# A change to a kernel

A Trainium2 kernel in raw Bass. Each change is traced through the code before it is run; then its result is given, and at the end why.

## The inputs

From the reference program:

~~~python
D_MODEL = 1024
BATCH = 1
SEQ = 1024
DEPTH = 1
DEC_BATCH = 8
DEC_SEQ = 1
PAST_LEN = 512
PAGE_SIZE = 128
R_HEADS = 4
R_DK = 128
R_DV = 256
R_CHUNK = 128
R_ROT_BASE = 10000.0
A_HEADS = 4
A_DQ = 64
A_DV = 2 * A_DQ
A_QBLOCK = 128
ROPE_THETA = 500000.0
ROT_DIM = A_DQ // 4
R_QK_W = R_HEADS * R_DK
R_V_W = R_HEADS * R_DV
A_QK_W = A_HEADS * 2 * A_DQ
A_V_W = A_HEADS * A_DV
_IN_SIZES = (R_QK_W, R_QK_W, R_V_W, A_QK_W, A_QK_W, A_V_W, D_MODEL, D_MODEL)
IN_COLS = sum(_IN_SIZES)
IN_SPLITS = tuple(int(s) for s in np.cumsum(_IN_SIZES)[:-1])
P_HEADS = 8
P_NKEYS = 128
P_NEXPERTS = P_NKEYS * P_NKEYS
P_DKEY = 256
P_TOPK = 16
P_TOKBLOCK = 128
NORM_EPS = 1e-6
SUBLN_EPS = 1e-5
kernel_name = 'retention_diffattn_peer_hybrid_step'
_drawn_inputs = setup_inputs
def setup_inputs(seed: int = 0) -> dict:
    key = jax.random.key(seed)
    ks = jax.random.split(key, 24)
    f32 = jnp.float32
    n_pages = PAST_LEN // PAGE_SIZE
    n_pool = (DEC_BATCH * n_pages * 5) // 4
    def nrm(k, shape, scale):
        return jax.random.normal(k, shape, f32) * scale
    def gain(k, shape):
        return 1.0 + 0.01 * jax.random.normal(k, shape, f32)
    page_table = jax.random.permutation(ks[5], n_pool)[:DEC_BATCH * n_pages].reshape(DEC_BATCH, n_pages).astype(jnp.int32)
    return {
        'x_prompt': nrm(ks[0], (BATCH, SEQ, D_MODEL), 1.0),
        'x_sample': nrm(ks[1], (DEC_BATCH, DEC_SEQ, D_MODEL), 1.0),
        'state_ret': nrm(ks[2], (DEPTH, DEC_BATCH, R_HEADS, R_DK, R_DV), 0.5),
        'cache_k': nrm(ks[3], (DEPTH, n_pool, PAGE_SIZE, A_HEADS, 2 * A_DQ), 1.0),
        'cache_v': nrm(ks[4], (DEPTH, n_pool, PAGE_SIZE, A_HEADS, A_DV), 1.0),
        'page_table': page_table,
        'g_mix': gain(ks[6], (DEPTH, D_MODEL)),
        'w_in': nrm(ks[7], (DEPTH, D_MODEL, IN_COLS), D_MODEL ** -0.5),
        'lam_q1': nrm(ks[8], (DEPTH, A_DQ), 0.1),
        'lam_k1': nrm(ks[9], (DEPTH, A_DQ), 0.1),
        'lam_q2': nrm(ks[10], (DEPTH, A_DQ), 0.1),
        'lam_k2': nrm(ks[11], (DEPTH, A_DQ), 0.1),
        'g_subln': gain(ks[12], (DEPTH, A_DV)),
        'w_br_ret': nrm(ks[13], (DEPTH, R_V_W, D_MODEL), R_V_W ** -0.5),
        'w_br_att': nrm(ks[14], (DEPTH, A_V_W, D_MODEL), A_V_W ** -0.5),
        'w_out': nrm(ks[15], (DEPTH, D_MODEL, D_MODEL), D_MODEL ** -0.5),
        'g_ffn': gain(ks[16], (DEPTH, D_MODEL)),
        'w_query': nrm(ks[17], (DEPTH, D_MODEL, P_HEADS * P_DKEY), D_MODEL ** -0.5),
        'sub_keys': nrm(ks[18], (DEPTH, P_HEADS, 2, P_NKEYS, P_DKEY // 2), (P_DKEY // 2) ** -0.5),
        'expert_u': nrm(ks[19], (DEPTH, P_NEXPERTS, D_MODEL), D_MODEL ** -0.5),
        'expert_v': nrm(ks[20], (DEPTH, P_NEXPERTS, D_MODEL), 0.5),
        'g_final': gain(ks[21], (D_MODEL,)),
    }
def setup_inputs(seed=0):
    import zlib
    import numpy as np
    out = dict(_drawn_inputs(seed))
    spreads = {}
    factors = {'lam_k1': 3.374, 'lam_q2': 3.456, 'g_subln': 65.031, 'g_final': 161.74, 'g_ffn': 18.113}
    for name, (base, spread) in spreads.items():
        noise = np.random.default_rng([zlib.crc32(name.encode()), seed]).standard_normal(out[name].shape)
        drawn = base * np.exp(spread * noise) if base else spread * noise
        out[name] = __import__('jax').numpy.asarray(drawn.astype(out[name].dtype))
    for name, factor in factors.items():
        out[name] = (out[name] * factor).astype(out[name].dtype)
    return out
~~~

## The kernel

This version passes the check below. Parts that the changes do not touch are left out, as marked.

~~~python
from contextlib import ExitStack
import numpy as np
import concourse.bass as bass
from concourse import mybir
from concourse.alu_op_type import AluOpType as ALU
F32 = mybir.dt.float32
F32R = mybir.dt.float32r
U32 = mybir.dt.uint32
I32 = mybir.dt.int32
ACT = mybir.ActivationFunctionType
AX_X = mybir.AxisListType.X
ds = bass.ds
P = 128
# ... lines 14 to 18 left out
NT = SEQ // P
TB = T // 3
BLOCKS = [(b * TB, (b + 1) * TB) for b in range(3)]
BANK = 512
RH, RDK, RDV = 4, 128, 256
AH, ADQ, ADV = 4, 64, 128
# ... lines 25 to 28 left out
PH, NK, TOPK = 8, 128, 16
# ... lines 30 to 34 left out
ONE = 1
GC = 4
TILES = [(t, t * P, P) for t in range(NT)] + [(NT, SEQ, NS)]
class Chain:
    def __init__(self, eng, sem, base=0):
        self.eng, self.sem, self.base, self.n = eng, sem, base, 0
    def __call__(self, ins):
        ins.then_inc(self.sem, 1)
        self.n += 1
        self.eng.wait_ge(self.sem, ONE + self.base + self.n)
# ... lines 45 to 48 left out
    def sem(self, name):
        self.sems.append(self.enter_context(self.nc.semaphore(name)))
        return self.sems[-1]
# ... lines 52 to 67 left out
        def sb(name, shape, dt=F32, ctx=top):
            return ctx.enter_context(nc.sbuf_tensor(name, shape, dt))
        def sem(name, ctx=top):
            return ctx.enter_context(nc.semaphore(name))
# ... lines 72 to 113 left out
def norm_rows(nc, name, ctx, ps, ident, zT, src, gain_cols, const_ready, consts, extra=None):
    def sb(n, shape):
        return ctx.enter_context(nc.sbuf_tensor(f"{name}_{n}", shape, F32))
    def sem(n):
        return ctx.sem(f"{name}_{n}")
# ... lines 119 to 139 left out
    def _(sp):
        consts(sp)
        def step(it, u, rows):
            sp.wait_ge(scaled[u], ONE + it)
            row = (2 * it + u) * P
            sp.dma_start(x[0:rows, u, :], src[ds(row, rows), :]).then_inc(loaded[u], 16)
        over_tiles(sp, step)
    @block.scalar
    def _(act):
        def step(it, u, rows):
            act.wait_ge(loaded[u], ONE + 16 * it + 16)
            nc.scalar.activation(junk[0:rows, :], x[0:rows, u, :], ACT.Square,
                                 accum_out=st[0:rows, u, 0:1]).then_inc(squared[u], 1)
            act.wait_ge(mean[u], ONE + it + 1)
            nc.scalar.activation(st[0:rows, u, 2:3], st[0:rows, u, 1:2], ACT.Sqrt).then_inc(root[u], 1)
        over_tiles(act, step)
    @block.vector
    def _(dve):
        def step(it, u, rows):
            dve.wait_ge(squared[u], ONE + it + 1)
            nc.vector.tensor_scalar(st[0:rows, u, 1:2], st[0:rows, u, 0:1], 1.0 / D, EPS,
                                    ALU.mult, ALU.add).then_inc(mean[u], 1)
            dve.wait_ge(root[u], ONE + it + 1)
            nc.vector.reciprocal(st[0:rows, u, 3:4], st[0:rows, u, 2:3]).then_inc(inverse[u], 1)
            dve.wait_ge(inverse[u], ONE + it + 1)
            dve.wait_ge(turned[u], ONE + it)
            nc.vector.tensor_scalar(z[0:rows, u, :], x[0:rows, u, :], st[0:rows, u, 3:4], None,
                                    ALU.mult).then_inc(scaled[u], 1)
            dve.wait_ge(turned[u], ONE + it + 1)
            col = (2 * it + u) * P
            nc.vector.tensor_tensor(
                zT[:, :, ds(col, rows)],
                ps[:, 2 * u:2 * u + 2, :].rearrange("p b (c r) -> p (b c) r", r=P)[:, :, 0:rows],
                gain_cols[:, :].unsqueeze(2).to_broadcast([P, KD, rows]), ALU.mult).then_inc(kept[u], 1)
        over_tiles(dve, step)
    @block.tensor
    def _(pe):
        pe.wait_ge(const_ready[0], ONE + const_ready[1])
        def step(it, u, rows):
            pe.wait_ge(scaled[u], ONE + it + 1)
            pe.wait_ge(kept[u], ONE + it)
            for c in range(KD):
                last = nc.tensor.transpose(ps[:, 2 * u + c // 4, (c % 4) * P:(c % 4) * P + rows],
                                           z[0:rows, u, c * P:(c + 1) * P], ident[0:rows, 0:rows])
            last.then_inc(turned[u], 1)
        over_tiles(pe, step)
def norm_phase(nc, a, ps, ident, zT, lam):
    with Scope(nc) as ctx:
# ... lines 188 to 200 left out
        def find_lambda(block):
            @block.vector
            def _(dve):
# ... lines 204 to 206 left out
                nc.vector.tensor_reduce(le[:, 0:2], lp[:, :, :], AX_X, ALU.add).then_inc(s_sum, 1)
# ... lines 208 to 212 left out
            def _(pool):
                pool.wait_ge(s_exp, ONE + 1)
                nc.gpsimd.tensor_tensor(le[:, 0:1], le[:, 2:3], le[:, 3:4], ALU.subtract).then_inc(s_exp, 1)
                pool.wait_ge(s_exp, ONE + 2)
                nc.gpsimd.tensor_scalar(lam[:, :], le[:, 0:1], LAM_INIT, None, ALU.add).then_inc(s_exp, 1)
# ... lines 218 to 225 left out
def retention_phase(nc, a, ps, ident, zT, rT, s_rqk, s_rv):
    with Scope(nc) as ctx:
        def sb(n, shape, dt=F32):
            return ctx.enter_context(nc.sbuf_tensor("ret_" + n, shape, dt))
        def sem(n):
            return ctx.sem("ret_" + n)
# ... lines 232 to 250 left out
        chain, rotated, k_dec_ready = sem("chain"), sem("rotated_ready"), sem("kd_ready")
# ... lines 252 to 260 left out
        NLINK = 5
# ... lines 262 to 275 left out
        def _(pool):
            def copy_tile(t):
                pool.wait_ge(v_ready, ONE + t)
                nc.gpsimd.tensor_copy(zc[:, :, :], zT[:, :, ds(t * P, P)]).then_inc(z_ready, 1)
# ... lines 280 to 345 left out
        def _(dve):
            def rotate(t, rows, out, base):
# ... lines 348 to 359 left out
                nc.vector.tensor_tensor(out[:, :, :, 1], u1, u2, ALU.add).then_inc(rotated, 1)
# ... lines 361 to 366 left out
            def chunk(t):
# ... lines 368 to 377 left out
                nc.vector.tensor_scalar(st[:, 1, :], st[:, 0, :], 1.0 / RDV, EPS, ALU.mult,
                                        ALU.add).then_inc(mean, 1)
# ... lines 380 to 400 left out
        def _(act):
# ... lines 402 to 405 left out
            def chunk(t):
                act.wait_ge(out_ready, ONE + t + 1)
                for h in range(RH):
                    if h:
                        act.wait_ge(sq_step, ONE + (RH - 1) * t + h)
                    ins = nc.scalar.activation(junk[:, :], ps[:, 4 + h // 2, (h % 2) * RDV:(h % 2 + 1) * RDV],
                                               ACT.Square, accum_out=st[:, 0, h:h + 1])
                    ins.then_inc(sq_step if h < RH - 1 else squares, 1)
# ... lines 414 to 429 left out
def attention_projection(nc, a, ps, ident, zT, QT, KT, VA, s_aqk, s_av):
    with Scope(nc) as ctx:
        def sb(n, shape, dt=F32):
            return ctx.enter_context(nc.sbuf_tensor("ap_" + n, shape, dt))
        def sem(n):
            return ctx.sem("ap_" + n)
# ... lines 436 to 447 left out
        def _(sp):
# ... lines 449 to 451 left out
            with sp.Fori(0, NT) as t:
                sp.wait_ge(rotated, ONE + t + 1)
                sp.dma_start(a["o_k_p"][ds(t * P, P), :], qk[:, NG // 2:, :]).then_inc(k_stored, 16)
# ... lines 455 to 462 left out
        def _(pool):
            with pool.Fori(0, NT) as t:
                pool.wait_ge(projected, ONE + t)
                nc.gpsimd.tensor_copy(zc[:, :, :], zT[:, :, ds(t * P, P)]).then_inc(z_ready, 1)
# ... lines 467 to 488 left out
        def _(dve):
            def rotate(t, rows, out, x):
# ... lines 491 to 502 left out
                nc.vector.tensor_tensor(out[:, :, 8:16], w[:, 2], w[:, 3], ALU.add).then_inc(rotated, 1)
# ... lines 504 to 524 left out
def attention_phase(nc, a, ps, ident, QT, KT, VA, aT, lam):
    with Scope(nc) as ctx:
        def sb(n, shape, dt=F32):
            return ctx.enter_context(nc.sbuf_tensor("at_" + n, shape, dt))
        def sem(n):
            return ctx.sem("at_" + n)
# ... lines 531 to 534 left out
        sm = sb("sums", [P, 2, 4])
# ... lines 536 to 541 left out
        chain, out_kept, mean, root = sem("chain"), sem("out_kept"), sem("mean"), sem("root")
# ... lines 543 to 597 left out
        def _(dve):
# ... lines 599 to 609 left out
            def combine(s):
# ... lines 611 to 617 left out
                nc.vector.scalar_tensor_tensor(out=p0, in0=p0, scalar=w[:, 2:3], in1=p1, op0=ALU.mult,
                                               op1=ALU.subtract).then_inc(combined, 1)
            def norm_tile(t):
# ... lines 621 to 623 left out
                nc.vector.tensor_scalar(st[:, 1, :], st[:, 0, :], 1.0 / ADV, SUB_EPS, ALU.mult,
                                        ALU.add).then_inc(mean, 1)
# ... lines 626 to 690 left out
def sample_phase(nc, a, ps, ident, s_rqk, s_rv, s_aqk, s_av, rT, aT, lam):
    J = NS * RH
    R = 2 * J
    with Scope(nc) as ctx:
        def sb(n, shape, dt=F32):
            return ctx.enter_context(nc.sbuf_tensor("sa_" + n, shape, dt))
        def sem(n):
            return ctx.sem("sa_" + n)
# ... lines 699 to 728 left out
        o2_ready, picked, o3_ready, a_mean, a_root, a_norm, a_turned, a_kept = (sem(n) for n in (
# ... lines 730 to 732 left out
        chain = sem("chain")
# ... lines 734 to 783 left out
        def _(pe):
# ... lines 785 to 818 left out
            for half in range(2):
                last = nc.tensor.transpose(ps[:, 7, half * J:(half + 1) * J], rn[:, half * P:(half + 1) * P],
# ... lines 821 to 823 left out
            for pg in range(NPAGE):
                last = nc.tensor.transpose(ps[:, 0, pg * R:(pg + 1) * R], pr[:, pg * PAGE:(pg + 1) * PAGE],
                                           ident[0:R, 0:R])
            last.then_inc(p_turned, 1)
            pe.wait_ge(self_ready, ONE + 1)
            nc.tensor.transpose(ps[0:NS, 1, 0:R], pn[:, :], ident[0:R, 0:R]).then_inc(self_turned, 1)
            pe.wait_ge(p_kept, ONE + 2)
            for b in range(NS):
                pe.wait_ge(v_in[b % 2], 16 * NPAGE * (b // 2 + 1))
                for pg in range(NPAGE):
                    last = nc.tensor.matmul(ps[0:R, 3, :], pz[:, pg, b * R:(b + 1) * R], vpg[:, b % 2, pg, :],
                                            start=(b == 0 and pg == 0), stop=False)
                last.then_inc(v_used, 1)
            nc.tensor.matmul(ps[0:R, 3, :], pnT[:, :], s_av[:, :], start=False, stop=True).then_inc(summed, 1)
            pe.wait_ge(o2_ready, ONE + 1)
            nc.tensor.matmul(ps[0:NS, 2, :], sel[:, 2:2 + NS], o2[:, :, :].rearrange("p h e -> p (h e)"),
                             start=True, stop=True).then_inc(picked, 1)
# ... lines 841 to 846 left out
        def _(dve):
            link = Chain(dve, chain)
# ... lines 849 to 860 left out
            for c in range(2):
                rows = slice(c * ADQ, (c + 1) * ADQ)
                nc.vector.tensor_copy(qb[rows, c:J * R:R + 2].rearrange("p (b h) -> p b h", b=NS),
# ... lines 864 to 866 left out
            for b in range(NS):
# ... lines 868 to 870 left out
                for h in range(RH):
                    j = b * RH + h
                    last = nc.vector.scalar_tensor_tensor(
                        out=state[:, j, :], in0=state[:, j, :], scalar=gamma[h],
                        in1=ps[:, 2 * (b % 2) + h // 2, (h % 2) * RDV:(h % 2 + 1) * RDV],
                        op0=ALU.mult, op1=ALU.add)
                last.then_inc(state_new, 1)
            dve.wait_ge(r_sq, ONE + 1)
            nc.vector.tensor_scalar(st[0:J, 1:2], st[0:J, 0:1], 1.0 / RDV, EPS, ALU.mult, ALU.add).then_inc(r_mean, 1)
# ... lines 880 to 883 left out
            nc.vector.tensor_copy(sc[:, 0:PAST], ps[0:R, 5, :])
            link(nc.vector.tensor_copy(sc[:, PAST:], ps[0:R, 6, 0:1]))
            link(nc.vector.tensor_reduce(st[:, 4:5], sc[:, :], AX_X, ALU.max))
            nc.vector.tensor_scalar(st[:, 5:6], st[:, 4:5], -SC, None, ALU.mult).then_inc(maxed, 1)
            dve.wait_ge(r_turned, ONE + 1)
            for half in range(2):
                last = nc.vector.tensor_copy(rT[:, half:KD:2, SEQ:T],
                                             ps[:, 7, half * J:(half + 1) * J].rearrange("p (b h) -> p h b", b=NS))
# ... lines 892 to 896 left out
            link(nc.vector.scalar_tensor_tensor(out=st[:, 4:5], in0=sel[:, 1:2], scalar=lam[0:R, 0:1],
                                                in1=sel[:, 0:1], op0=ALU.mult, op1=ALU.subtract))
            link(nc.vector.tensor_scalar(st[:, 5:6], st[:, 4:5], st[:, 7:8], -1.0, ALU.mult, ALU.mult))
            dve.wait_ge(p_turned, ONE + 1)
            for pg in range(NPAGE):
                last = nc.vector.tensor_copy(
                    pz[:, pg, :].rearrange("p (b w) -> p b w", b=NS)[:, :, 0:8],
                    ps[:, 0, pg * R:(pg + 1) * R].rearrange("p (b w) -> p b w", b=NS))
            last.then_inc(p_kept, 1)
            dve.wait_ge(self_turned, ONE + 1)
            nc.vector.tensor_copy(pnT[:, :], ps[0:NS, 1, 0:R]).then_inc(p_kept, 1)
            dve.wait_ge(summed, ONE + 1)
            nc.vector.scalar_tensor_tensor(
                out=o2[:, :, :], in0=ps[0:R, 3, :].rearrange("p (h e) -> p h e", h=AH), scalar=st[:, 5:6],
                in1=sel[:, 2 + NS:].unsqueeze(2).to_broadcast([R, AH, ADV]), op0=ALU.mult,
                op1=ALU.mult).then_inc(o2_ready, 1)
            dve.wait_ge(picked, ONE + 1)
            link(nc.vector.tensor_copy(o3[:, :, :], ps[0:NS, 2, :].rearrange("p (h e) -> p h e", h=AH)))
            link(nc.vector.tensor_tensor(osq[:, :, :], o3[:, :, :], o3[:, :, :], ALU.mult))
            link(nc.vector.tensor_reduce(ost[:, 0, :], osq[:, :, :], AX_X, ALU.add))
            nc.vector.tensor_scalar(ost[:, 1, :], ost[:, 0, :], 1.0 / ADV, SUB_EPS, ALU.mult, ALU.add).then_inc(a_mean, 1)
            dve.wait_ge(a_root, ONE + 1)
            link(nc.vector.reciprocal(ost[:, 3, :], ost[:, 2, :]))
            nc.vector.tensor_tensor(on[:, :, :], o3[:, :, :], ost[:, 3, :].unsqueeze(2).to_broadcast([NS, AH, ADV]),
# ... lines 921 to 924 left out
def merge_phase(nc, a, ps, zT, rT, aT, mT):
    NW = 2 * KD + KD + AH
    with Scope(nc) as ctx:
# ... lines 928 to 930 left out
        def sem(n):
            return ctx.sem("mg_" + n)
        w_in = [sem(f"w_loaded{u}") for u in range(2)]
        ready, gated, mult, merged = ([sem(f"{n}{s}") for s in range(2)] for n in
                                      ("products_ready", "gates_ready", "gated", "merged"))
# ... lines 936 to 938 left out
        def _(sp):
            def load(it, u):
                sp.dma_start(w[:, u, :, :], a["w_merge"][ds(2 * it + u, 1)].rearrange("o p k n -> p (o k) n")
# ... lines 942 to 944 left out
            with sp.Fori(1, KD // 2) as it:
# ... lines 946 to 950 left out
        def _(pe):
            with pe.Fori(0, KD // 2) as it:
                for k, (u, b) in enumerate(steps):
                    s, lo, hi = k % 2, *BLOCKS[b]
# ... lines 955 to 958 left out
                    for bank, x, cnt in ((0, zT, KD), (1, zT, KD), (2, rT, KD), (3, aT, AH)):
                        for c in range(cnt):
                            last = nc.tensor.matmul(ps[:, 4 * s + bank, 0:TB], w[:, u, n, :], x[:, c, lo:hi],
# ... lines 962 to 965 left out
        def _(act):
            with act.Fori(0, KD // 2) as it:
# ... lines 968 to 974 left out
        def _(dve):
            with dve.Fori(0, KD // 2) as it:
                for k, (u, b) in enumerate(steps):
                    s, lo, hi = k % 2, *BLOCKS[b]
# ... lines 979 to 983 left out
                    nc.vector.tensor_tensor(mT[:, ds(2 * it + u, 1), lo:hi], pd[:, s, 0:1, :], pd[:, s, 1:2, :],
                                            ALU.add).then_inc(merged[s], 1)
def residual_phase(nc, a, ps, mT, h_dram):
    with Scope(nc) as ctx:
# ... lines 988 to 991 left out
        def sem(n):
            return ctx.sem("rs_" + n)
# ... lines 994 to 996 left out
        def over_tiles(eng, step):
            with eng.Fori(0, NT // 2) as it:
                for u in range(2):
                    step(it, u, P)
            step(NT // 2, 0, NS)
        block = ctx.block()
        @block.sync
        def _(sp):
            sp.dma_start(w[:, :, :], a["w_out"]).then_inc(s_w, 16)
            def load(it, u, rows):
                sp.wait_ge(added[u], ONE + it)
                sp.dma_start(x[0:rows, u, :], a["x"][ds((2 * it + u) * P, rows), :]).then_inc(x_in[u], 16)
            over_tiles(sp, load)
        @block.scalar
        def _(act):
            def store(it, u, rows):
                act.wait_ge(added[u], ONE + it + 1)
                act.dma_start(h_dram[ds((2 * it + u) * P, rows), :], h[0:rows, u, :]).then_inc(out[u], 16)
# ... lines 1015 to 1018 left out
        def _(pool):
            def copy(it, u, rows):
                pool.wait_ge(ready[u], ONE + it)
                nc.gpsimd.tensor_copy(mc[:, u, :, 0:rows], mT[:, :, ds((2 * it + u) * P, rows)]).then_inc(m_in[u], 1)
# ... lines 1023 to 1036 left out
        def _(dve):
            def add(it, u, rows):
# ... lines 1039 to 1041 left out
                nc.vector.tensor_tensor(h[0:rows, u, :], x[0:rows, u, :],
                                        ps[0:rows, 2 * u:2 * u + 2, :].rearrange("p b n -> p (b n)"),
                                        ALU.add).then_inc(added[u], 1)
            over_tiles(dve, add)
def routing_phase(nc, a, ps, ident, z2T, gT, iT, jT):
    NTT = NT + 1
    with Scope(nc) as ctx:
        def sb(n, shape, dt=F32):
            return ctx.enter_context(nc.sbuf_tensor("rt_" + n, shape, dt))
        def sem(n):
            return ctx.sem("rt_" + n)
        wq = sb("wq", [P, 2, KD, P])
        sk = sb("sub_keys", [P, 2 * PH, NK])
        qT = sb("qT", [P, 2, T])
        sc, sc2 = sb("scores", [P, 2, NTT, NK]), sb("scores_rest", [P, NTT, NK])
# ... lines 1057 to 1069 stand in the diff
        s_sk = sem("sub_keys_loaded")
        w_in = [sem(f"wq_loaded{c}") for c in range(2)]
        q_ready, q_kept = [sem(f"q_ready{c}") for c in range(2)], [sem(f"q_kept{c}") for c in range(2)]
        s_ready, s_kept = sem("scores_ready"), sem("scores_kept")
# ... lines 1074 to 1084 stand in the diff
            sp.dma_start(sk[:, :, :], a["sub_keysT"]).then_inc(s_sk, 16)
            with sp.Fori(0, PH) as h:
                for c in range(2):
                    sp.wait_ge(q_ready[c], ONE + h)
                    sp.dma_start(wq[:, c, :, :], a["w_query"][ds(2 * h + c, 1)].rearrange("o p k n -> p (o k) n")
                                 ).then_inc(w_in[c], 16)
        @block.gpsimd
        def _(pool):
            for c in range(2):
                nc.gpsimd.memset(sc[:, c, NT, :], 0.0).then_inc(zeroed, 1)
# ... lines 1095 to 1100 stand in the diff
            with pe.Fori(0, PH) as h:
                for c in range(2):
                    pe.wait_ge(w_in[c], ONE + 16 * h + 16)
                    pe.wait_ge(q_kept[c], ONE + h)
                    for b, (lo, hi) in enumerate(BLOCKS):
                        for k in range(KD):
                            last = nc.tensor.matmul(ps[:, 3 * c + b, 0:TB], wq[:, c, k, :], z2T[:, k, lo:hi],
                                                    start=(k == 0), stop=(k == KD - 1))
                    last.then_inc(q_ready[c], 1)
                for c in range(2):
                    pe.wait_ge(q_kept[c], ONE + h + 1)
                    for n, (lo, hi) in enumerate(GROUPS):
# ... lines 1113 to 1115 left out
                        else:
                            pe.wait_ge(s_kept, ONE + 6 * h)
                        for t in range(lo, hi):
                            r = P if t < NT else NS
                            last = nc.tensor.matmul(ps[0:r, 6 + m % 2, (t - lo) * NK:(t - lo + 1) * NK],
                                                    qT[:, c, t * P:t * P + r],
                                                    sk[:, ds(2 * h + c, 1), :].rearrange("p o n -> p (o n)"),
                                                    start=True, stop=True)
# ... lines 1124 to 1130 stand in the diff
                last.then_inc(turned, 1)
                pe.wait_ge(kept, ONE + n + 1)
        @block.scalar
        def _(act):
            act.wait_ge(zeroed, ONE + 3)
            with act.Fori(0, PH) as h:
                for c in range(2):
                    act.wait_ge(q_ready[c], ONE + h + 1)
# ... lines 1139 to 1141 left out
                for c in range(2):
                    act.wait_ge(s_used[c], ONE + h)
                    for n, (lo, hi) in enumerate(GROUPS):
                        m = 3 * c + n
                        act.wait_ge(s_ready, ONE + 6 * h + m + 1)
                        parts = [(lo, hi, P)] if hi <= NT else [(lo, NT, P), (NT, hi, NS)]
                        for x, y, r in parts:
                            last = nc.scalar.activation(
                                sc[0:r, c, x:y, :],
                                ps[0:r, 6 + m % 2, (x - lo) * NK:(y - lo) * NK].rearrange("p (t n) -> p t n", n=NK),
                                ACT.Copy)
                        last.then_inc(s_kept, 1)
            act.wait_ge(shifted, ONE + 1)
            nc.scalar.activation(ex[:, :, :, :].rearrange("p t h k -> p (t h k)"),
                                 sub[:, :, :, :].rearrange("p t h k -> p (t h k)"), ACT.Exp).then_inc(exped, 1)
            for n, dst in enumerate((gT, iT, jT)):
                act.wait_ge(turned, ONE + n + 1)
                nc.scalar.activation(dst[:, :], ps[:, 0:3, :].rearrange("p b n -> p (b n)")[:, 0:T],
                                     ACT.Copy).then_inc(kept, 1)
# ... lines 1161 to 1173 stand in the diff
                    carry()
                    for t in range(NTT):
                        nc.vector.max_index(idx(t)[:, 0:8], val(t)[:, 0:8], src(t))
                        last = nc.vector.match_replace(rest(t), val(t)[:, 0:8], src(t), NEGBIG)
                    link(last)
                    carry()
                    for t in range(NTT):
                        last = nc.vector.max(val(t)[:, 8:16], rest(t))
                    link(last)
                    carry()
                    for t in range(NTT):
                        last = nc.vector.max_index(idx(t)[:, 8:16], val(t)[:, 8:16], rest(t))
                    return last
                for c in range(2):
                    dve.wait_ge(s_kept, ONE + 6 * h + 3 * c + 3)
                    carry()
# ... lines 1190 to 1218 stand in the diff
                                    ).then_inc(shifted, 1)
            dve.wait_ge(exped, ONE + 1)
            link(nc.vector.tensor_reduce(sm[:, 0, :].rearrange("p (t h) -> p t h", h=PH), ex[:, :, :, :], AX_X, ALU.add))
            link(nc.vector.reciprocal(sm[:, 1, :], sm[:, 0, :]))
            nc.vector.tensor_tensor(gt[:, :, :, :], ex[:, :, :, :],
                                    sm[:, 1, :].rearrange("p (t h) -> p t h", h=PH).unsqueeze(3)
                                    .to_broadcast([P, NTT, PH, TOPK]), ALU.mult).then_inc(gates_ready, 1)
def gate_phase(nc, a, ps, gT, iT, jT, g_dram, g_sample):
    with Scope(nc) as ctx:
        def sb(n, shape, dt=F32):
            return ctx.enter_context(nc.sbuf_tensor("ga_" + n, shape, dt))
        def sem(n):
            return ctx.sem("ga_" + n)
        GT = 8
# ... lines 1233 to 1242 left out
        def over_steps(eng, step, tile=None):
            with eng.Fori(0, NT // 2) as tp:
                for u in range(2):
                    if tile:
                        tile(tp, u)
                    with eng.Fori(0, PER // SETS) as g:
                        for s in range(SETS):
                            step((2 * tp + u) * (PER // SETS) + g, s, u, (2 * tp + u) * P + (SETS * g + s) * GT,
                                 (SETS * g + s) * GT)
            step(NT * PER // SETS, 0, None, SEQ, 0)
        @block.gpsimd
        def _(pool):
# ... lines 1255 to 1257 left out
            def weigh(n, s, u, col, local):
                pool.wait_ge(hot_i[s], ONE + n + 1)
                nc.gpsimd.tensor_tensor(oi[:, s, :, :], oi[:, s, :, :],
                                        gT[:, ds(col, GT)].unsqueeze(2).to_broadcast([P, GT, NK]),
# ... lines 1262 to 1264 left out
        def _(dve):
            dve.wait_ge(io_ready, ONE + 2)
            def onehots(n, s, u, col, local):
                for hot, slot, index, ready, read in (
                        (oi, s, iT, hot_i[s], (done[s], n)),
                        (oj, s % 2, jT, hot_j[s], (done[(s + 2) % SETS], n + s // 2))):
                    dve.wait_ge(read[0], ONE + read[1])
                    last = nc.vector.tensor_tensor(
                        hot[:, slot, :, :], io[:, :].unsqueeze(1).to_broadcast([P, GT, NK]),
                        index[:, ds(col, GT)].unsqueeze(2).to_broadcast([P, GT, NK]), ALU.is_equal)
                    last.then_inc(ready, 1)
            over_steps(dve, onehots)
        @block.tensor
        def _(pe):
            def products(n, s, u, col, local):
# ... lines 1280 to 1288 left out
        def _(act):
            def keep(n, s, u, col, local):
                act.wait_ge(done[s], ONE + n + 1)
                dst = g_sample[:, :, :] if u is None else stage[:, u, :, ds(local, GT)]
                nc.scalar.activation(dst.rearrange("p i t -> p t i"),
# ... lines 1294 to 1299 left out
        def _(sp):
            with sp.Fori(0, NT // 2) as tp:
                for u in range(2):
                    for s in range(SETS):
                        sp.wait_ge(kept[s], ONE + (2 * tp + u + 1) * (PER // SETS))
                    sp.dma_start(g_dram[:, :, ds((2 * tp + u) * P, P)].rearrange("i j t -> j i t"),
# ... lines 1306 to 1308 left out
def expert_phase(nc, a, ps, ident, z2T, g_dram, g_sample, h_dram, top, left):
    zh = top.enter_context(nc.sbuf_tensor("z2_hi", [P, KD, T], F32R, side="right"))
    zl = top.enter_context(nc.sbuf_tensor("z2_lo", [P, KD, T], F32R, side="right"))
    with Scope(nc) as ctx:
# ... lines 1313 to 1319 left out
        def _(dve):
            for k in range(KD):
                dve.wait_ge(s_hi, ONE + k + 1)
                nc.vector.tensor_tensor(zl[:, k, :], z2T[:, k, :], zh[:, k, :].bitcast(F32),
                                        ALU.subtract).then_inc(s_lo, 1)
# ... lines 1325 to 1327 left out
    OUT = [(k, lo, hi) for k in range(KD) for lo, hi in BLOCKS]
    outer = ExitStack()
    with outer:
        accT = outer.enter_context(nc.sbuf_tensor("accT", [P, KD, T], F32))
        with Scope(nc) as ctx:
            def sb(n, shape, dt=F32):
                return ctx.enter_context(nc.sbuf_tensor("ex_" + n, shape, dt))
            def sem(n):
                return ctx.sem("ex_" + n)
# ... lines 1337 to 1350 left out
            def _(sp):
                def load_u(n):
                    sp.wait_ge(u_lo, ONE + n)
                    sp.dma_start(Ur[:, :, :], a["expert_uT"][ds(n, 1)].rearrange("o p k e -> p (o k) e")
                                 ).then_inc(u_in, 16)
                load_u(0)
                with sp.Fori(1, NK) as n:
                    load_u(n)
            @block.gpsimd
            def _(pool):
                def load_g(n):
                    pool.wait_ge(weighed, ONE + n)
                    pool.dma_start(G[:, :], g_dram[ds(n, 1)].rearrange("o j t -> j (o t)")).then_inc(g_in, 16)
                def load_v(n):
                    pool.wait_ge(v_lo, ONE + n)
                    pool.dma_start(Vr[:, :], a["expert_v"][ds(n * P, P), :]).then_inc(v_in, 16)
                nc.gpsimd.memset(accT[:, :, :], 0.0).then_inc(acc_set, 1)
                with pool.Fori(0, NG) as g:
# ... lines 1369 to 1376 left out
            def over_groups(body):
                def run(eng):
                    body(eng, 0, True, False)
                    with eng.Fori(1, NG - 1) as g:
# ... lines 1381 to 1383 left out
            def hidden(pe, g, c, first):
                n = GC * g + c
                pe.wait_ge(u_lo, ONE + n + 1)
                if not first or c >= 2:
                    pe.wait_ge(gelu, ONE + n - 1)
                if first and c == 0:
                    pe.wait_ge(f_added, ONE)
                s = c % 2
                for b, (lo, hi) in enumerate(BLOCKS):
                    for k in range(KD):
                        for i, (u, z) in enumerate(((Uh, zh), (Uh, zl), (Ul, zh))):
                            last = nc.tensor.matmul(ps[:, 3 * s + b, 0:TB], u[:, s, k, :], z[:, k, lo:hi],
                                                    start=(k == 0 and i == 0), stop=(k == KD - 1 and i == 2))
                last.then_inc(h_ready, 1)
            def values(pe, g):
                pe.wait_ge(a_lo, ONE + GC * g + GC)
                pe.wait_ge(v_lo, ONE + GC * g + GC)
                for m, (k, lo, hi) in enumerate(OUT):
                    pe.wait_ge(f_added, ONE + NB * g + max(m - 1, 0))
                    for c in range(GC):
                        for i, (v, x) in enumerate(((Vh, Ah), (Vh, Al), (Vl, Ah))):
                            last = nc.tensor.matmul(ps[:, 6 + m % 2, 0:TB], v[:, c, k * P:(k + 1) * P],
                                                    x[:, c, lo:hi],
# ... lines 1407 to 1409 left out
            def _(pe):
                def body(pe, g, first, last):
                    hidden(pe, g, 0, first)
                    hidden(pe, g, 1, first)
                    if not first:
                        values(pe, g - 1)
                    hidden(pe, g, 2, first)
                    hidden(pe, g, 3, first)
# ... lines 1418 to 1420 left out
            def _(act):
                def split_u(n, s, first=False):
                    act.wait_ge(u_in, ONE + 16 * n + 16)
                    if not first:
                        act.wait_ge(h_ready, ONE + n - 1)
                    nc.scalar.activation(Uh[:, s, :, :], Ur[:, :, :], ACT.Copy).then_inc(u_hi, 1)
                def gelus(g, c, first):
                    n, s = GC * g + c, c % 2
                    act.wait_ge(h_ready, ONE + n + 1)
                    if not first or c >= 2:
# ... lines 1431 to 1442 left out
                def body(act, g, first, last):
                    split_u(GC * g + 2, 0)
                    gelus(g, 0, first)
                    split_u(GC * g + 3, 1)
                    gelus(g, 1, first)
# ... lines 1448 to 1451 left out
                    gelus(g, 2, first)
# ... lines 1453 to 1465 left out
            def _(dve):
                def split_u(n, s):
                    dve.wait_ge(u_hi, ONE + n + 1)
                    nc.vector.tensor_tensor(Ul[:, s, :, :], Ur[:, :, :], Uh[:, s, :, :].bitcast(F32),
                                            ALU.subtract).then_inc(u_lo, 1)
# ... lines 1471 to 1477 left out
                def split_a(g, c):
                    dve.wait_ge(a_hi, ONE + GC * g + c + 1)
                    nc.vector.tensor_tensor(Al[:, c, :], gl[:, c % 2, :], Ah[:, c, :].bitcast(F32),
                                            ALU.subtract).then_inc(a_lo, 1)
                def split_v(g, c):
                    dve.wait_ge(v_hi, ONE + GC * g + c + 1)
                    nc.vector.tensor_tensor(Vl[:, c, :], Vr[:, :], Vh[:, c, :].bitcast(F32),
                                            ALU.subtract).then_inc(v_lo, 1)
                def add(g, start, end):
                    for m, (k, lo, hi) in list(enumerate(OUT))[start:end]:
                        dve.wait_ge(f_ready, ONE + NB * g + m + 1)
                        nc.vector.tensor_tensor(accT[:, k, lo:hi], accT[:, k, lo:hi], ps[:, 6 + m % 2, 0:TB],
                                                ALU.add).then_inc(f_added, 1)
# ... lines 1491 to 1519 left out
def final_phase(nc, a, ps, ident, accT, h_dram):
    NTT = NT + 1
    with Scope(nc) as ctx:
        def sb(n, shape):
            return ctx.enter_context(nc.sbuf_tensor("fn_" + n, shape, F32))
# ... lines 1525 to 1530 left out
        def _(sp):
# ... lines 1532 to 1534 left out
            for t, lo, r in TILES:
                sp.wait_ge(ready, ONE + t + 1)
                sp.dma_start(a["o_y_p"][lo:lo + r, :] if t < NT else a["o_y_s"], rows[0:r, t, :]).then_inc(out, 16)
            sp.wait_ge(out, ONE + 16 * NTT)
# ... lines 1539 to 1559 left out
        def _(dve):
            nc.vector.memset(st[:, 0, :], 1.0).then_inc(s_z, 1)
            dve.wait_ge(s_h, ONE + 32)
            for t, lo, r in TILES:
                dve.wait_ge(turned, ONE + t + 1)
                nc.vector.tensor_tensor(rows[0:r, t, :].rearrange("p (b n) -> p b n", n=BANK),
                                        rows[0:r, t, :].rearrange("p (b n) -> p b n", n=BANK),
                                        ps[0:r, 2 * (t % 4):2 * (t % 4) + 2, :], ALU.add).then_inc(added, 1)
            dve.wait_ge(sq, ONE + NTT)
            nc.vector.tensor_scalar(st[:, 1, :], st[:, 0, :], 1.0 / D, EPS, ALU.mult, ALU.add).then_inc(mean, 1)
# ... lines 1570 to 1576 left out
def tables():
    f = np.float32
    pos = np.zeros((NT + 1, P), f)
    pos[0:NT] = np.arange(SEQ, dtype=f).reshape(NT, P)
    pos[NT] = PAST
# ... lines 1582 to 1591 left out
    row = np.arange(2 * AH * NS)
    sample, head, second = row // (2 * AH), (row // 2) % AH, row % 2
# ... lines 1594 to 1646 left out
~~~

## The check

Each version is built for the chip and then run in the instruction-level simulator with its race detector on. The run must end, and the outputs must be finite and agree with the reference within bounds. A version can fail by a data race, a semaphore race, a deadlock, NaN or inf, wrong values, a read of memory that it has not written, or a refusal by the build. The simulator fills memory that was never written with NaN and refuses most reads of bytes that still belong to an earlier tile. The race detector takes semaphore waits and drains, with what follows from them, as order. Queue order serves between TensorE's matmuls and transposes, except in the row-tile case below; on another engine it does not order a compute instruction's write after an earlier compute instruction's read, whatever the distance. It also counts as data races, when nothing orders them, two engines on one PSUM bank and 32-partition quadrant, reads included; two matmuls from different row tiles of one tiling mode into one bank and quadrant; and two Pool instructions in which different Q7 cores both read or both write the same 16 partitions, the cores being counted from each operand's start partition. A wait on an engine's compute instruction covers its earlier compute instructions. Most reads of SBUF or PSUM bytes last written under another tensor's name are refused, padding included.

## Change 1, to the kernel above

~~~diff
--- before.py
+++ after.py
@@ -1057,13 +1057,19 @@
         v = sb("best", [P, 2, NTT, TOPK])
         vi = sb("best_index", [P, 2, NTT, TOPK], U32)
         vf = sb("best_index_f", [P, 2, NTT, TOPK])
-        cs, cs2 = sb("sums", [P, NTT, TOPK * TOPK]), sb("sums_rest", [P, NTT, TOPK * TOPK])
-        pos, pab = sb("pos", [P, NTT, TOPK], U32), sb("pos_ab", [P, 2, NTT, TOPK], U32)
-        paf = sb("pos_ab_f", [P, 2, NTT, TOPK])
+        R = TOPK // 2
+        LASTROW = R + 1
+        NSUM = (LASTROW + 1) * R
+        cs, cs2 = sb("sums", [P, NTT, NSUM]), sb("sums_rest", [P, NTT, NSUM])
+        pos, prc = sb("pos", [P, NTT, TOPK], U32), sb("pos_row_column", [P, 2, NTT, TOPK], U32)
+        prcf, ranks = sb("pos_row_column_f", [P, 2, NTT, TOPK]), sb("ranks", [P, 2, NTT, TOPK])
+        index = sb("index_by_rank", [P, 2, NTT, TOPK])
+        flag = sb("flag", [P, 2, NTT, TOPK])
+        hot = sb("rank_onehots", [P, 2 * NTT, TOPK, TOPK])
         it_i, it_f = sb("iota_i", [P, TOPK], I32), sb("iota_f", [P, TOPK])
         best = sb("best_sums", [P, NTT, TOPK])
         top = sb("top", [P, NTT, PH, TOPK])
-        ti, tj = sb("top_i", [P, NTT, PH, TOPK]), sb("top_j", [P, NTT, PH, TOPK])
+        tij = sb("top_ij", [P, 2 * NTT, PH, TOPK])
         sub, ex, gt = sb("shifted", [P, NTT, PH, TOPK]), sb("exps", [P, NTT, PH, TOPK]), sb("gates", [P, NTT, PH, TOPK])
         carrier = sb("wait_carrier", [P, 1])
         sm = sb("sums_e", [P, 2, NTT * PH])
@@ -1074,11 +1080,14 @@
         s_kept_c = [sem(f"scores_kept{c}") for c in range(2)]
         s_used = [sem(f"scores_used{c}") for c in range(2)]
         chain, zeroed, it_ready = sem("chain"), sem("zeroed"), sem("iota_ready")
+        pos_ready, decoded, pool_chain = sem("pos_ready"), sem("ranks_ready"), sem("pool_chain")
+        hots_ready, picked, looked_up = sem("onehots_ready"), sem("onehots_times_index"), sem("looked_up")
         shifted, exped, gates_ready, turned, kept = (sem(n) for n in (
             "shifted", "exped", "gates_ready", "turned", "kept"))
         GROUPS = [(0, 3), (3, 6), (6, 9)]
         NEGBIG = -3.0e38
-        NLINK = 2 * 4 + 1 + 5 + 2 + 2 * 3
+        NLINK = 2 * 4 + 1 + 5
+        NDECODE = 4
         block = ctx.block()
         @block.sync
         def _(sp):
@@ -1095,6 +1104,26 @@
             nc.gpsimd.iota(it_i[:, :], pattern=[[1, TOPK]], base=0, channel_multiplier=0).then_inc(zeroed, 1)
             pool.wait_ge(zeroed, ONE + 3)
             nc.gpsimd.tensor_copy(it_f[:, :], it_i[:, :]).then_inc(it_ready, 1)
+            with pool.Fori(0, PH) as h:
+                step = Chain(pool, pool_chain, h * NDECODE)
+                pool.wait_ge(pos_ready, ONE + h + 1)
+                pool.wait_ge(picked, ONE + h)
+                row, col = prcf[:, 0, :, :], prcf[:, 1, :, :]
+                nc.gpsimd.tensor_copy(index[:, :, :, :], vf[:, :, :, :])
+                step(nc.gpsimd.tensor_copy(prcf[:, :, :, :], prc[:, :, :, :]))
+                nc.gpsimd.tensor_scalar(flag[:, 0, :, :], row, float(LASTROW), None, ALU.is_equal)
+                nc.gpsimd.tensor_scalar(flag[:, 1, :, :], row, 1.0, float(R), ALU.is_equal, ALU.mult)
+                step(nc.gpsimd.tensor_scalar(ranks[:, 0, :, :], row, -1.0, 0.0, ALU.add, ALU.max))
+                step(nc.gpsimd.tensor_tensor(flag[:, 0, :, :], flag[:, 0, :, :], col, ALU.mult))
+                nc.gpsimd.tensor_tensor(ranks[:, 0, :, :], ranks[:, 0, :, :], flag[:, 0, :, :], ALU.add)
+                step(nc.gpsimd.tensor_tensor(ranks[:, 1, :, :], col, flag[:, 0, :, :], ALU.subtract))
+                nc.gpsimd.tensor_tensor(ranks[:, 1, :, :], ranks[:, 1, :, :], flag[:, 1, :, :], ALU.add
+                                        ).then_inc(decoded, 1)
+                assert step.n == NDECODE, step.n
+                pool.wait_ge(hots_ready, ONE + h + 1)
+                nc.gpsimd.tensor_tensor(hot[:, :, :, :], hot[:, :, :, :],
+                                        index[:, :, :, :].rearrange("p c t r -> p (c t) r").unsqueeze(2)
+                                        .to_broadcast([P, 2 * NTT, TOPK, TOPK]), ALU.mult).then_inc(picked, 1)
         @block.tensor
         def _(pe):
             pe.wait_ge(s_sk, ONE + 16)
@@ -1124,7 +1153,7 @@
                         last.then_inc(s_ready, 1)
             pe.wait_ge(gates_ready, ONE + 1)
             pe.wait_ge(s_kept, ONE + 6 * PH)
-            for n, src in enumerate((gt, ti, tj)):
+            for n, src in enumerate((gt, tij[:, 0:NTT], tij[:, NTT:2 * NTT])):
                 for t, lo, r in TILES:
                     last = nc.tensor.transpose(ps[:, t // 4, (t % 4) * P:(t % 4) * P + r],
                                                src[0:r, t, :, :].rearrange("p h k -> p (h k)"), ident[0:r, 0:r])
@@ -1161,13 +1190,24 @@
         @block.vector
         def _(dve):
             dve.wait_ge(it_ready, ONE + 1)
-            with dve.Fori(0, PH) as h:
-                step = Chain(dve, chain, h * NLINK)
+            def onehots(h):
+                dve.wait_ge(decoded, ONE + h + 1)
+                dve.wait_ge(looked_up, ONE + h)
+                nc.vector.tensor_tensor(
+                    hot[:, :, :, :],
+                    ranks[:, :, :, :].rearrange("p c t k -> p (c t) k").unsqueeze(3)
+                    .to_broadcast([P, 2 * NTT, TOPK, TOPK]),
+                    it_f[:, :].unsqueeze(1).unsqueeze(1).to_broadcast([P, 2 * NTT, TOPK, TOPK]), ALU.is_equal
+                    ).then_inc(hots_ready, 1)
+            def look_up(h):
+                dve.wait_ge(picked, ONE + h + 1)
+                nc.vector.tensor_reduce(tij[:, :, ds(h, 1), :].rearrange("p t o k -> p t (o k)"),
+                                        hot[:, :, :, :], AX_X, ALU.add).then_inc(looked_up, 1)
+            def head(h, first):
+                link = Chain(dve, chain, h * NLINK)
                 def carry():
                     nc.vector.memset(carrier[:, :], 0.0)
-                def link(ins):
-                    step(ins)
-                def top16(val, idx, src, rest, last_sem=None):
+                def top16(val, idx, src, rest):
                     for t in range(NTT):
                         last = nc.vector.max(val(t)[:, 0:8], src(t))
                     link(last)
@@ -1190,29 +1230,36 @@
                     last = top16(lambda t: v[:, c, t, :], lambda t: vi[:, c, t, :], lambda t: sc[:, c, t, :],
                                  lambda t: sc2[:, t, :])
                     last.then_inc(s_used[c], 1)
+                    if c == 0 and not first:
+                        onehots(h - 1)
                     dve.wait_ge(s_used[c], ONE + h + 1)
                     link(nc.vector.tensor_copy(vf[:, c, :, :], vi[:, c, :, :]))
+                def half(c, lo, hi):
+                    return v[:, c, :, lo:hi]
+                nc.vector.tensor_tensor(cs[:, :, 0:2 * R], half(1, 0, TOPK),
+                                        half(0, 0, 1).to_broadcast([P, NTT, TOPK]), ALU.add)
+                nc.vector.tensor_tensor(cs[:, :, LASTROW * R:NSUM], half(0, R, TOPK),
+                                        half(1, 0, 1).to_broadcast([P, NTT, R]), ALU.add)
                 link(nc.vector.tensor_tensor(
-                    cs[:, :, :].rearrange("p t (i j) -> p t i j", i=TOPK),
-                    v[:, 0, :, :].unsqueeze(3).to_broadcast([P, NTT, TOPK, TOPK]),
-                    v[:, 1, :, :].unsqueeze(2).to_broadcast([P, NTT, TOPK, TOPK]), ALU.add))
+                    cs[:, :, 2 * R:LASTROW * R].rearrange("p t (i j) -> p t i j", j=R),
+                    half(0, 1, R).unsqueeze(3).to_broadcast([P, NTT, R - 1, R]),
+                    half(1, 0, R).unsqueeze(2).to_broadcast([P, NTT, R - 1, R]), ALU.add))
                 carry()
                 link(top16(lambda t: best[:, t, :], lambda t: pos[:, t, :], lambda t: cs[:, t, :],
                            lambda t: cs2[:, t, :]))
+                nc.vector.tensor_scalar(prc[:, 0, :, :], pos[:, :, :], 3, None, ALU.logical_shift_right)
+                nc.vector.tensor_scalar(prc[:, 1, :, :], pos[:, :, :], R - 1, None, ALU.bitwise_and
+                                        ).then_inc(pos_ready, 1)
                 link(nc.vector.tensor_copy(top[:, :, ds(h, 1), :].rearrange("p t o k -> p t (o k)"), best[:, :, :]))
-                nc.vector.tensor_scalar(pab[:, 0, :, :], pos[:, :, :], 4, None, ALU.logical_shift_right)
-                link(nc.vector.tensor_scalar(pab[:, 1, :, :], pos[:, :, :], 15, None, ALU.bitwise_and))
-                link(nc.vector.tensor_copy(paf[:, :, :, :], pab[:, :, :, :]))
-                for c, dst in ((0, ti), (1, tj)):
-                    eq = (cs, cs2)[c][:, :, :].rearrange("p t (k r) -> p t k r", k=TOPK)
-                    link(nc.vector.tensor_tensor(
-                        eq, paf[:, c, :, :].unsqueeze(3).to_broadcast([P, NTT, TOPK, TOPK]),
-                        it_f[:, :].unsqueeze(1).unsqueeze(1).to_broadcast([P, NTT, TOPK, TOPK]), ALU.is_equal))
-                    link(nc.vector.tensor_tensor(
-                        eq, eq, vf[:, c, :, :].unsqueeze(2).to_broadcast([P, NTT, TOPK, TOPK]), ALU.mult))
-                    link(nc.vector.tensor_reduce(dst[:, :, ds(h, 1), :].rearrange("p t o k -> p t (o k)"), eq,
-                                                 AX_X, ALU.add))
-                assert step.n == NLINK, step.n
+                if not first:
+                    look_up(h - 1)
+                assert link.n == NLINK, link.n
+            head(0, True)
+            with dve.Fori(1, PH) as h:
+                head(h, False)
+            onehots(PH - 1)
+            look_up(PH - 1)
+            dve.wait_ge(looked_up, ONE + PH)
             link = Chain(dve, chain, PH * NLINK)
             nc.vector.tensor_tensor(sub[:, :, :, :], top[:, :, :, :],
                                     top[:, :, :, 0:1].to_broadcast([P, NTT, PH, TOPK]), ALU.subtract
~~~

### Trace

1. The diff, in order.
 - Tiles: `cs`, `cs2` shrink to `[P, 9, NSUM]`; `pab`/`paf` become `prc`/`prcf`; `ranks`, `index`, `flag` and `hot` are new; `ti`/`tj` become one `tij` of 18 tiles.
 - Semaphores: `pos_ready`, `decoded`, `pool_chain`, `hots_ready`, `picked`, `looked_up`; `NLINK` drops, `NDECODE = 4`.
 - Pool: a loop over heads decodes positions and multiplies `hot` by `index`.
 - TensorE: transposes read `tij[:, 0:NTT]` and `tij[:, NTT:2 * NTT]`.
 - VectorE: `onehots`, `look_up` and `head`; the lookup of a head runs one head late; the 256-sum table becomes 80 sums.

2. Does the table still hold all 16 best pairs? R = 8, LASTROW = 9, NSUM = 10 * 8 = 80. With both lists in descending order, a pair (i, j) can be needed only if (i+1)(j+1) <= 16. Columns 0:16 hold i = 0, j = 0..15. Columns 16:72 hold i = 1..7 with j = 0..7; i = 1 needs j up to 7, which is there. Columns 72:80 hold i = 8..15 with j = 0; i = 8 needs (j+1) <= 16/9, so j = 0 only. Rounded addition keeps the order, so the set is complete. Shapes: `half(0, 1, R)` has 7 entries against (72-16)/8 = 7 rows; the last write has 8 against 8.

3. Does the decoding invert that layout? `row` = pos >> 3, `col` = pos & 7. Position 5: row 0, col 5: i = max(-1,0) = 0, j = 5. Position 13: row 1, col 5: i = 0, flag1 = 8, j = 13. Position 16: row 2: i = 1, j = 0. Position 71: row 8, col 7: i = 7, j = 7. Position 79: row 9, col 7: flag0 = 1 then 7, i = 8+7 = 15, j = 7-7 = 0. All agree.

4. Pool chain count. `step` is called on the `prcf` copy, `ranks[:, 0]`, the `flag` product and `ranks[:, 1]`: 4 = NDECODE. Dependencies: `row`/`col` are read after step 1; `flag[:, 0]` and `ranks[:, 0]` after step 2; the product after step 3; the last add of `flag[:, 1]` after step 4. `index` and `prcf` are written before step 1, whose wait covers the earlier copy. The Trainium skill (GPSIMD Engine Reference) warns that consecutive Pool instructions are no barrier between Q7 cores; here every operand starts at partition 0 over 128 partitions, so a core meets only its own 16, and the waits order the dependent pairs anyway.

5. VectorE chain count. Each `c`: `top16` links three times, plus `link` of the `vf` copy: 4, twice, 8. The `cs` link: 1. The third `top16`: 3, its returned instruction 1, the `top` copy 1: 5. The sum is 14, and NLINK = 8+1+5 = 14. The two unlinked `cs` writes precede the linked third, whose wait covers them. The unlinked `prc` writes precede the linked `top` copy, so the next head's write to `pos` has the reads of `pos` behind a wait.

6. Can Pool read `vf` or `prc` while VectorE rewrites them? Pool in head h copies `vf` and `prc` after `pos_ready` reaches ONE+h+1; the increment is on the second `prc` write, after both linked `vf` copies. In head h+1 VectorE writes `vf[:, 0]` only after `onehots(h)`, whose `dve.wait_ge(decoded, ONE + h + 1)` follows both Pool copies. The `prc` writes come later still. For head 0 nothing precedes. Ordered.

7. Can Pool rewrite `index`, `prcf`, `flag` or `ranks` too early? At head h it waits `picked >= ONE + h`, given by its own product of head h-1, which covers all its earlier reads. `ranks` is read by VectorE in `onehots(h-1)`; Pool waited `hots_ready >= ONE + h` before the product of head h-1, so that read is finished. Closed in head 1 and in head 7 alike.

8. `hot` passes from VectorE to Pool to VectorE. `onehots(h)` writes and increments `hots_ready`; Pool waits ONE+h+1, multiplies in place, increments `picked`; `look_up(h)` waits ONE+h+1 and reads; the next write waits `looked_up >= ONE + h`, and for `onehots(1)` that is one increment, from `look_up(0)`. The first write covers all 18*16*16 elements, so none is read unwritten.

9. Is there a cycle? Head 0: `pos_ready` = ONE+1, no lookup. Pool decodes, `decoded` = ONE+1, then waits `hots_ready`. Head 1, c = 0: `onehots(0)` needs `decoded` ONE+1, met; Pool finishes `picked` = ONE+1 and waits for `pos_ready` ONE+2, which VectorE gives before `look_up(0)`, itself already satisfiable. Head 4 repeats with 3. Head 7 gives `pos_ready` ONE+8; then `onehots(7)` and `look_up(7)` bring `looked_up` to ONE+8, the final wait. The score side only needs `s_used`, incremented before `onehots`, so TensorE and ScalarE do not depend on Pool's loop. Pool reaches that loop after `zeroed` ONE+3 from its own three instructions. No cycle.

10. Semaphore race? Inside the block each new semaphore has one incrementing engine, and each waiter's target is a cumulative count. `pool_chain` has base h*4, the VectorE chain h*14 with the tail at 8*14. No clear is added inside the block.

11. Product and layout. `hot[ct, k, r]` is rank == r, multiplied by `index[ct, r]` and summed over r: the index at that rank. The merged (c t) order puts i in tiles 0..8 and j in 9..17, as the TensorE slices take them. `look_up` writes all eight heads; `dve.wait_ge(looked_up, ONE + PH)` precedes the instructions that lead to `gates_ready`, on which TensorE waits. Rows 8..127 of tile 8 come from zeroed `sc`, so everything there is finite.

12. Legality and space. All new Pool operands lie in SBUF. Broadcast patterns have at most four dims including partitions, and in-place elementwise writes use the same pattern. The Trainium skill does not say which compare operators Pool's `tensor_scalar` accepts, so `is_equal` there is a residual risk. Growth: `hot` 18432, four tiles replacing one `paf` +3456, `cs`/`cs2` -12672: 9216 bytes per partition. The listed tiles of this phase sum to about 101 KB, and `z2T` with `gT`, `iT`, `jT` adds about 45 KB, far under 208 KiB.

13. Weighing. No fault followed from a step. The riskiest new access is VectorE's overwrite of `vf[:, 0]` while Pool copies `vf`; `dve.wait_ge(decoded, ONE + h + 1)`, placed before that copy for c = 0, closes it. The forecast is a pass, with the Pool compare and the left-out lines as residue.

Verdict before the run: it passes the check (chance of passing: 88 in 100).

### Result

The version passed the check.

## Why change 1 passed

A near version failed with a data race:

~~~text
RaceCondition: Single-core race (core 0)
WRITE(rt_index_by_rank) without proper synchronization with prior op READ(rt_index_by_rank) which is Pool instruction #82, but this WRITE is only synchronized with Pool instructions through #81.
Prior Instruction I-4865 :  PL TensorTensor wait:S[rt_onehots_ready]>=R[Pool_tmp_4838] out=[dt.float32@rt_rank_onehots_set:[[4608, 128], [1, 4608]]] in=[dt.float32@rt_rank_onehots_set:[[4608, 128], [1, 4608]], dt.float32@rt_index_by_rank_set:[[288, 128], [16, 18], [0, 16], [1, 16]]] op=AluOpType.mult  update:S[rt_onehots_times_index]++1
[cut]
~~~

From that version to this one:

~~~diff
--- before.py
+++ after.py
@@ -1108,4 +1108,5 @@
                 step = Chain(pool, pool_chain, h * NDECODE)
                 pool.wait_ge(pos_ready, ONE + h + 1)
+                pool.wait_ge(picked, ONE + h)
                 row, col = prcf[:, 0, :, :], prcf[:, 1, :, :]
                 nc.gpsimd.tensor_copy(index[:, :, :, :], vf[:, :, :, :])
@@ -1192,4 +1193,5 @@
             def onehots(h):
                 dve.wait_ge(decoded, ONE + h + 1)
+                dve.wait_ge(looked_up, ONE + h)
                 nc.vector.tensor_tensor(
                     hot[:, :, :, :],
~~~

The easiest place to break is the start of Pool's next head. The product of one head reads `index`, and the next head opens with `nc.gpsimd.tensor_copy(index[:, :, :, :], vf[:, :, :, :])`. The check states the rule: outside TensorE, queue order does not order a write after an earlier read.

`pool.wait_ge(picked, ONE + h)` closes this. The product of head h-1 makes increment h of `picked`, so for h = 1 the copy waits for the first product. Without that line, `pos_ready` says only that VectorE has finished its sums, after a wait on `decoded` of the head before, which covers Pool's decoding there but not the product that follows it. The near version's message matches: the prior read is Pool instruction #82, the `mult` reading `rt_index_by_rank`, and the write is synchronized only through #81. The printed part of the message does not show the writing instruction; the only printed writer of `index` is that copy.

The second added line, `dve.wait_ge(looked_up, ONE + h)`, is not what this message names. Between heads, the linked waits of `head` already cover `look_up`. After the loop, `look_up(6)` is followed directly by `onehots(7)`, and `decoded` can be met earlier, so there that line orders the overwrite of `hot` after the read. Its absence alone is not run.

On a chip, both Pool operands start at partition 0 and the Trainium skill (GPSIMD Engine Reference) says a core starts the next instruction after finishing its share, so harm there looks unlikely; not run.

The trace in hindsight. The forecast was right. One statement in step 9 is false: in heads after the first, `s_used[1]` is incremented after `onehots(h - 1)`, which waits on Pool's `decoded`, so ScalarE and TensorE do depend on Pool's loop through VectorE. There is still no cycle, since `decoded` of head h-1 needs only `pos_ready` of that head and Pool's own earlier product. Step 7 decided it: it named the rewrite of `index` and closed it with `picked >= ONE + h`, the very line the near version lacks. Step 13 ranked the overwrite of `vf[:, 0]` as riskiest; that one is also closed, by `decoded`. Step 8 cited the `looked_up` wait, tracing `onehots(1)` but not the tail after `look_up(6)`, where the line matters. The recounts hold: 14 links, 4 decode links, 80 sums, 9216 bytes of growth. The result settles step 12's doubt about `is_equal` in Pool's `tensor_scalar` for the build and simulator only.

To carry over. When a loop on Pool or VectorE rewrites a buffer that the same engine read in the previous trip, look for a drain or a wait that covers that read, on its own increment or on that of a later compute instruction of the engine, and check the trips peeled off after the loop separately.
